# A change to a kernel

A Trainium2 kernel in raw Bass. Each change is traced through the code before it is run; then its result is given, and at the end why.

## The inputs

From the reference program:

~~~python
D_MODEL = 1024
BATCH = 1
SEQ = 256
DEPTH = 2
CHUNK = 64
EPS = 1e-6
NEG_INF = -1e30
HEAD_DIM = 64
N_Q_HEADS = 8
N_KV_HEADS = 2
Q_WIDTH = N_Q_HEADS * HEAD_DIM
KV_WIDTH = N_KV_HEADS * HEAD_DIM
WINDOW = 128
WINDOW_CHUNKS = WINDOW // CHUNK
ROPE_THETA = 500000.0
ROT_DIM = HEAD_DIM // 4
LRU_WIDTH = D_MODEL // 2
LRU_BLOCKS = 8
LRU_BLOCK = LRU_WIDTH // LRU_BLOCKS
CONV_WIDTH = 4
LRU_C = 8.0
IN_SPLITS = (Q_WIDTH, Q_WIDTH + KV_WIDTH, Q_WIDTH + 2 * KV_WIDTH, Q_WIDTH + 2 * KV_WIDTH + LRU_WIDTH)
IN_WIDTH = Q_WIDTH + 2 * KV_WIDTH + 2 * LRU_WIDTH
MIX_WIDTH = Q_WIDTH + LRU_WIDTH
SSM_GROUP = 16
SSM_GROUPS = D_MODEL // SSM_GROUP
SSM_STATE = 64
DT_MIN = 0.001
DT_MAX = 0.1
N_GROUPS = 4
EXPERTS_PER_GROUP = 4
N_EXPERTS = N_GROUPS * EXPERTS_PER_GROUP
TOP_K = 2
D_FF_EXPERT = 512
N_AB = (DEPTH + 1) // 2
N_C = DEPTH // 2
kernel_name = "hybrid_swa_rglru_s5_hmoe_block"
~~~

The reference program's inputs, by name, type and shape:

~~~text
x: float32 [1, 256, 1024]
c: float32 [1, 1024]
positions: int32 [1, 256]
ada_w: float32 [2, 1024, 6144]
ada_b: float32 [2, 6144]
norm_mix_g: float32 [2, 1024]
norm_ffn_g: float32 [2, 1024]
ab_w_in: float32 [1, 1024, 1792]
ab_sinks: float32 [1, 8]
ab_conv_w: float32 [1, 4, 512]
ab_conv_b: float32 [1, 512]
ab_gate_a_w: float32 [1, 8, 64, 64]
ab_gate_a_b: float32 [1, 512]
ab_gate_x_w: float32 [1, 8, 64, 64]
ab_gate_x_b: float32 [1, 512]
ab_lambda: float32 [1, 512]
ab_w_out: float32 [1, 1024, 1024]
s5_a_re: float32 [1, 64, 64]
s5_a_im: float32 [1, 64, 64]
s5_log_dt: float32 [1, 64]
s5_b_re: float32 [1, 64, 64, 16]
s5_b_im: float32 [1, 64, 64, 16]
s5_c_re: float32 [1, 64, 16, 64]
s5_c_im: float32 [1, 64, 16, 64]
s5_d: float32 [1, 64, 16]
s5_glu_w: float32 [1, 1024, 2048]
s5_glu_b: float32 [1, 2048]
moe_wg: float32 [2, 1024, 4]
moe_bg: float32 [2, 4]
moe_we: float32 [2, 1024, 4, 4]
moe_be: float32 [2, 4, 4]
moe_w1: float32 [2, 16, 1024, 512]
moe_w3: float32 [2, 16, 1024, 512]
moe_w2: float32 [2, 16, 512, 1024]
final_g: float32 [1024]
~~~

## The kernel

This version passes the check below. Parts that the changes do not touch are left out, as marked.

~~~python
from contextlib import ExitStack
import concourse.bass as bass
from concourse import mybir
F32 = mybir.dt.float32
I32 = mybir.dt.int32
ALU = mybir.AluOpType
ACT = mybir.ActivationFunctionType
AX = mybir.AxisListType
P = 128
D = 1024
T = 256
NB = T // P
KD = D // P
HALF = 512
CHUNK = 64
HEAD = 64
NQ, NKV = 8, 2
# ... lines 18 to 23 left out
NG, EPG = 4, 4
FF = 512
KF = FF // P
# ... lines 27 to 29 left out
STATE, CH = 64, 16
NQT = 32
# ... lines 32 to 34 left out
SLOTS = 6
# ... lines 36 to 38 left out
N_WIN, N_WOUT, N_GLU = 4, 2, 4
PER_GROUP = 3 * EPG
N_MOE = NG * PER_GROUP
MOE_BASE = (N_WIN + N_WOUT, N_WIN + N_WOUT + N_MOE + N_GLU)
GLU_BASE = N_WIN + N_WOUT + N_MOE
ORDER = [("w1", 0), ("w3", 0), ("w1", 1), ("w3", 1), ("w2", 0), ("w1", 2), ("w3", 2), ("w2", 1),
         ("w1", 3), ("w3", 3), ("w2", 2), ("w2", 3)]
# ... lines 46 to 52 stand in the diff
PRIMED = dict.fromkeys(('bu_ready', 'q_used', 'yv_ready', 'q_ready', 'bu_used', 'he_ready', 'y_dve', 'mod1_evac', 'over_yg0', 'over_yg1', 'act_ready', 'heT_ready', 'y_act', 'sil_ready'), 1)
PRIMED.update(q_used=2, q_ready=2)
ROWS = {}
# ... lines 56 to 62 left out
class Chain:
    def __init__(self, eng, sem):
        self.eng, self.sem, self.n, self.off = eng, sem, 0, 0
    def link(self, ins):
        ins.then_inc(self.sem, 1)
        self.n += 1
        self.eng.wait_ge(self.sem, self.off + self.n)
# ... lines 70 to 74 left out
def build(nc, a, out):
    ctx = ExitStack()
    with ctx:
        def sb(name, shape, dt=F32):
            return ctx.enter_context(nc.sbuf_tensor(name, shape, dt))
        sems = {}
        def S(name):
            if name not in sems:
                sems[name] = ctx.enter_context(nc.semaphore(name))
            return sems[name]
# ... lines 85 to 88 left out
        yg = sb("yg", [P, NG, D])
# ... lines 90 to 92 left out
        before = sb("before", [P, P])
        slot_no = sb("slot_no", [P, P])
# ... lines 95 to 102 left out
        rt = sb("rt", [P, 320])
        rti = sb("rti", [P, 2 + NG], I32)
        slot_hi = sb("slot_hi", [P, P])
        half_of = sb("half_of", [P, 2])
        work = sb("work", [P, WORK])
        PS = ctx.enter_context(nc.psum_tensor("PS", [P, 8, HALF], F32))
        bank = [PS[:, i, :] for i in range(8)]
# ... lines 110 to 138 left out
        assert o <= WORK - 4 * NQT * 16, o
        mixT = yg[:, 0:2, :].rearrange("p a (k t) -> p (a k) t", t=T)
        lr_r = yg[:, 2, :].rearrange("p (k t) -> p k t", t=T)
        lr_i = yg[:, 3, :].rearrange("p (k t) -> p k t", t=T)
# ... lines 143 to 149 left out
        pick = w3(o, NB, NG + 1, P); o += NB * (NG + 1) * P
        sil = w3(o, HALF); o += HALF
        he = w3(o, HALF); o += HALF
# ... lines 153 to 159 stand in the diff
        hg = hT[:, 0:4, :].rearrange("p k t -> p (k t)").rearrange("p (k s) -> p k s", s=P)
        pickT = hT[:, 4:8, :].rearrange("p k t -> p (k t)").rearrange("p (g t) -> p g t", t=T)
        o = T0
        BT = w3(o, 2, KD, P); o += 2 * KD * P
        CT = w3(o, 2, KD, P); o += 2 * KD * P
        s5c = w3(o, 5, NQT); o += 5 * NQT
        E = w3(o, 4, NQT, 16)
        Bl = w3(o, 2, NQT, CH)
        s5i = w3(o + 2 * NQT * CH, 3, P)
        o += 4 * NQT * 16
# ... lines 170 to 172 left out
        bt1 = w3(o, NQT, CH); o += NQT * CH
        bt2 = w3(o, NQT, CH); o += NQT * CH
# ... lines 175 to 193 left out
        def col(name, k):
            at, n = ROWS[name]
# ... lines 196 to 198 left out
        def loaded(eng, n, i=None):
            v = 16 * (n // SLOTS + 1)
            eng.wait_ge(S(f"loaded{n % SLOTS}"), v if i is None else v + i * (16 * PER_GROUP // SLOTS))
        def u3(n, c=HALF):
            return ring[:, n % SLOTS, :].rearrange("p (k c) -> p k c", c=c)
        ada_v = a["ada_w"].rearrange("l (k p) n -> l p k n", p=P)
# ... lines 205 to 209 left out
        def moe_src(L, w, e):
            return moe_v[w][L, :, e, :, :]
        block = ctx.enter_context(nc.Block())
        @block.sync
        def _(sp_):
# ... lines 215 to 218 left out
            def free_slot(n):
                m = n - SLOTS
                if m < 0:
                    return
                if m in reader:
                    sp_.wait_ge(S(reader[m][0]), reader[m][1])
                else:
                    L = int(m >= MOE_BASE[1])
                    w, e = ORDER[(m - MOE_BASE[L]) % PER_GROUP]
                    sp_.wait_ge(S(signal[w]), 16 * L + EPG * ((m - MOE_BASE[L]) // PER_GROUP) + e + 1)
            def send(n, src, c, width):
                free_slot(n)
                sp_.dma_start(u3(n, c)[:, :, 0:width], src).then_inc(S(f"loaded{n % SLOTS}"), 16)
            def send_expert(L, j, group):
                w, e = ORDER[j]
# ... lines 234 to 255 stand in the diff
                for j in range(SLOTS):
                    free_slot(n0 + j)
                    send_expert(L, j, 0)
                with sp_.Fori(0, NG - 1) as i:
                    for half in range(2):
                        for j in range(SLOTS):
                            w, e = ORDER[j + (0 if half == 0 else SLOTS)]
                            sp_.wait_ge(S(signal[w]), 16 * L + e + 1 + i * EPG)
                            send_expert(L, j + (SLOTS if half == 0 else 0), i + half)
                for j in range(SLOTS, PER_GROUP):
                    free_slot(n0 + (NG - 1) * PER_GROUP + j)
                    send_expert(L, j, NG - 1)
                sp_.wait_ge(S("over_known"), L + 1)
# ... lines 269 to 279 stand in the diff
                        send(GLU_BASE + j, glu[:, :, q * HALF:(q + 1) * HALF], HALF, HALF)
            for b in range(NB):
                sp_.wait_ge(S("out_ready"), b + 1)
                sp_.dma_start(out[0, b * P:(b + 1) * P, :], xhat[:, b, :]).then_inc(S("out_stored"), 16)
            sp_.wait_ge(S("out_stored"), 16 * NB)
        @block.gpsimd
        def _(pool):
# ... lines 287 to 291 left out
            def ada_load(h, j, wait):
                L, r = h
                if wait is not None:
                    pool.wait_ge(S("gemv_done"), wait)
                u, kh = r // 2, r % 2
                pool.dma_start(aring[:, j % ASLOTS, :].rearrange("p (k c) -> p k c", c=HALF),
                               ada_v[L, :, kh * 4:kh * 4 + 4, u * HALF:(u + 1) * HALF]).then_inc(
# ... lines 299 to 311 left out
            g.memset(half_of[64:P, 1:2], 0.0).then_inc(S("consts_ready"), 1)
# ... lines 313 to 349 left out
            with pool.Fori(0, NG) as i:
                for j in range(6):
                    u, kh = j // 2, j % 2
                    pool.wait_ge(S("gemv_done"), A_HALVES + j - ASLOTS + 1 + i * 6)
# ... lines 354 to 382 left out
        def _(act):
            s = nc.scalar
            for name in ('act_ready', 'heT_ready', 'y_act', 'sil_ready'):
                act.sem_inc(S(name), PRIMED[name])
# ... lines 387 to 393 left out
            for name, (at, n) in ROWS.items():
                dst = rows[at:at + n, :]
# ... lines 396 to 401 left out
                act.dma_start(dst, src).then_inc(S("rows_in"), 16)
# ... lines 403 to 407 left out
            for L in range(2):
# ... lines 409 to 412 left out
                act.dma_start(rb[:, L, NG:], a["moe_be"][L:L + 1].rearrange("l g e -> l (g e)").to_broadcast(
                    [P, NG * EPG])).then_inc(S("small_in"), 16)
            s5_rows = a["s5_a_re"][0].rearrange("(q g) p -> q (g p)", g=2)
            s.dma_start(s5i[0:NQT, 0, :], s5_rows).then_inc(S("s5_in"), 16)
            s.dma_start(s5i[0:NQT, 1, :], a["s5_a_im"][0].rearrange("(q g) p -> q (g p)", g=2)).then_inc(S("s5_in"), 16)
            s.dma_start(s5i[0:NQT, 2, 0:2], a["s5_log_dt"][0].rearrange("(q g) -> q g", g=2)).then_inc(S("s5_in"), 16)
# ... lines 419 to 448 left out
            s.activation(rope[:, 4:6, :], rope[:, 2:4, :], ACT.Sin).then_inc(S("rope_ready"), 1)
# ... lines 450 to 466 left out
            s.activation(qT[:, :, :], PS[:, 4:6, :].rearrange("p b (j t) -> p (b j) t", j=2), ACT.Copy).then_inc(
# ... lines 468 to 500 left out
            for j in range(LT):
                last = s.activation(lr_u[:, j, :], lr_r[:, j, :], ACT.Exp, scale=sp[:, 3, j:j + 1])
# ... lines 503 to 507 left out
            for v, name in enumerate(("s5_c_re", "s5_c_im")):
                for u in range(2):
                    s.dma_start(Cn[:, v, :, u * 64:(u + 1) * 64],
                                a[name][0].rearrange("(k g) c p -> (g c) k p", k=KD)).then_inc(S("cn_in"), 16)
# ... lines 512 to 521 stand in the diff
                    s.activation(BT[:, v, hf * 4:hf * 4 + 4, :], bank[4 + hf].rearrange("p (k n) -> p k n", n=P),
                                 ACT.Copy).then_inc(S("bt_evac"), 1)
            for w in range(2):
                for hf in range(2):
                    act.wait_ge(S("ct_ps"), 2 * w + hf + 1)
                    for u in range(2):
                        pr_ = slice(u * 64, u * 64 + 64)
                        dst = CT[pr_, w, hf * 4:hf * 4 + 4, :].rearrange("p k (q g c) -> p (k q) g c", g=2, c=CH)[:, :, u, :]
                        src = bank[6][pr_, :].rearrange("p (k g c) -> p k g c", g=2, c=CH)[:, :, u, :]
                        s.activation(dst, src, ACT.Copy, scale=-1.0 if w else 1.0).then_inc(S("ct_evac"), 1)
            def ffn(L):
                n = 2 * L + 1
# ... lines 534 to 542 stand in the diff
                    for k in range(0, 4):
                        last = s.activation(hg[:, k, :], bank[0][:, k * P:(k + 1) * P], ACT.Identity,
# ... lines 545 to 547 left out
                with act.Fori(0, NG) as i:
# ... lines 549 to 552 left out
                    def he_t(e):
                        act.wait_ge(S("heT_ps"), 16 * L + 4 * i + e + 1)
                        s.activation(heT[:, :], bank[6], ACT.Copy).then_inc(S("heT_ready"), 1)
# ... lines 556 to 564 left out
                    act.wait_ge(S("y_ps"), 16 * L + 4 * i + 4)
                    s.activation(yg[:, bass.ds(i, 1), 0:HALF], bank[4].unsqueeze(1), ACT.Identity, scale=gcur[:, EPG:EPG + 1]).then_inc(
                        S("y_act"), 1)
                gate_row(n)
                act.wait_ge(S("over_known"), L + 1)
# ... lines 570 to 576 stand in the diff
            ffn(0)
            norm(2)
# ... lines 579 to 590 left out
            with act.Fori(0, KD // 2) as kk:
# ... lines 592 to 606 left out
            act.dma_start(fing, a["final_g"].rearrange("(o n) -> o n", o=1).to_broadcast([P, D])).then_inc(S("fg_in"), 16)
            norm(4)
        @block.vector
        def _(dve):
            v = nc.vector
            for name in ('yv_ready', 'q_ready', 'bu_used', 'he_ready', 'y_dve', 'mod1_evac', 'over_yg0', 'over_yg1'):
                dve.sem_inc(S(name), PRIMED[name])
# ... lines 614 to 618 left out
            def fold(r, w, done):
                u, kh = r // 2 % 3, r % 2
                if kh:
                    dve.wait_ge(S("gemv_done"), done)
                for kk in range(4):
                    k = kh * 4 + kk
                    if k == 0:
                        ins = v.tensor_scalar(acc[:, u, :], w[:, kk, :], condc[:, k:k + 1], None, ALU.mult)
                    else:
                        ins = v.scalar_tensor_tensor(acc[:, u, :], w[:, kk, :], condc[:, k:k + 1], acc[:, u, :],
                                                     ALU.mult, ALU.add)
                    if kk < 3:
                        link(ins)
                    else:
                        ins.then_inc(S("gemv_done"), 1)
            def gemv0(lo, hi):
                for r in range(lo, hi):
# ... lines 636 to 644 stand in the diff
            def reduce_angle(src, turns, lo, hi):
                link(v.tensor_scalar(turns, src, 1.0 / (2 * PI), MAGIC, ALU.mult, ALU.add))
# ... lines 647 to 654 left out
            def norm(n):
# ... lines 656 to 660 left out
                v.tensor_scalar(stat[:, 2:4], stat[:, 0:2], 1.0 / D, EPS, ALU.mult, ALU.add).then_inc(S("var_ready"), 1)
# ... lines 662 to 679 left out
            at, n = ROWS["lam"]
# ... lines 681 to 696 left out
            def mod_scale(n, done=True):
                L, sec = n // 2, (SC_M if n % 2 == 0 else SC_F)
                at = ROWS[("mix0", "ffn0", "mix1", "ffn1")[n]][0]
# ... lines 700 to 804 left out
            def residual(n, waits, psum):
# ... lines 806 to 812 left out
                        last = v.tensor_tensor(x[:, b, h * HALF:(h + 1) * HALF], x[:, b, h * HALF:(h + 1) * HALF],
                                               tmp[:, h, :], ALU.add)
# ... lines 815 to 821 stand in the diff
            link(v.tensor_tensor(h2(5), h2(0), dtb, ALU.mult))
# ... lines 823 to 829 stand in the diff
            link(v.tensor_scalar(R[q, 12, :], R[q, 12, :], -1.0, None, ALU.add))
            tt(14, 0, 0, ALU.mult)
            tt(15, 1, 1, ALU.mult)
            tt(14, 14, 15, ALU.add)
            link(v.reciprocal(R[q, 14, :], R[q, 14, :]))
# ... lines 835 to 841 left out
            v.tensor_tensor(R[q, 11, :], R[q, 16, :], R[q, 14, :], ALU.mult).then_inc(S("s5_rows"), 1)
            dve.wait_ge(S("s5_cols_ps"), 1)
            link(v.tensor_copy(s5c[:, :, :], bank[6][:, 0:5 * NQT].rearrange("p (r q) -> p r q", r=5)))
            cb = lambda r: s5c[:, r, :].unsqueeze(2).to_broadcast([P, NQT, CH])
            dve.wait_ge(S("tables_zero"), 2)
            for w, (s1, s2, op) in enumerate(((0, 1, ALU.subtract), (1, 0, ALU.add))):
                link(v.tensor_tensor(bt1[:, :, :], Bl[:, s1, :, :], cb(3), ALU.mult))
                link(v.tensor_tensor(bt2[:, :, :], Bl[:, s2, :, :], cb(4), ALU.mult))
                for u in range(2):
                    pr_ = slice(u * 64, u * 64 + 64)
                    dst = Bp[pr_, w].rearrange("p k (q g c) -> p (k q) g c", g=2, c=CH)[:, :, u, :]
                    v.tensor_tensor(dst, bt1[pr_, :, :], bt2[pr_, :, :], op).then_inc(S("bp_ready"), 1)
# ... lines 854 to 856 left out
            def ffn(L):
# ... lines 858 to 866 left out
                r8 = lambda o: rt[:, o:o + 8].rearrange("p (b g) -> p b g", b=NB)
# ... lines 868 to 872 left out
                def first_max(val, mx, oh, key):
                    link(v.tensor_reduce(mx, val, AX.X, ALU.max))
                    link(v.tensor_tensor(oh, val, bc(mx), ALU.is_equal))
                    link(v.tensor_tensor(oh, oh, prio, ALU.mult))
                    link(v.tensor_reduce(key, oh, AX.X, ALU.max))
                    link(v.tensor_tensor(oh, oh, bc(key), ALU.is_equal))
                oh = r8(48)
                first_max(lg4, r2(40), oh, r2(42))
                v.tensor_tensor(r8(56), lg4, bc(r2(40)), ALU.subtract).then_inc(S("lg_ready"), 1)
                le = lg[:, :, NG:].rearrange("p b (g e) -> p b g e", g=NG)
                sel = rt[:, 96:128].rearrange("p (b g e) -> p b g e", b=NB, g=NG)
                link(v.tensor_tensor(sel, le, oh.unsqueeze(3).to_broadcast([P, NB, NG, EPG]), ALU.mult))
                les = r8(128)
                link(v.tensor_reduce(les, sel.rearrange("p b g e -> p b e g"), AX.X, ALU.add))
                oh1, oh2 = r8(136), r8(144)
                first_max(les, r2(80), oh1, r2(42))
# ... lines 889 to 897 stand in the diff
                link(v.tensor_tensor(r2(90), r2(88), r2(86), ALU.mult))
                gt = r8(160)
                link(v.tensor_tensor(gt, oh1, bc(r2(88)), ALU.mult))
                link(v.tensor_tensor(oh2, oh2, bc(r2(90)), ALU.mult))
                v.tensor_tensor(gt, gt, oh2, ALU.add).then_inc(S("gates_ready"), 1)
# ... lines 903 to 927 stand in the diff
                link(v.tensor_scalar(ov[:, :, 1], rk, float(P), None, ALU.is_equal))
                for g_ in range(NG):
                    last = v.tensor_scalar(r8(200)[:, :, g_], oh[:, :, g_], float(g_), None, ALU.mult)
                link(last)
                link(v.tensor_reduce(r2(208), r8(200), AX.X, ALU.add))
                v.tensor_tensor(ov[:, :, 1], ov[:, :, 1], r2(208), ALU.mult).then_inc(S("ov_ready"), 1)
                dve.wait_ge(S("gsl_ps"), L + 1)
                link(v.tensor_copy(gsl[:, :, 0:EPG], bank[5][:, 16:16 + 20].rearrange("p (g e) -> p g e", e=EPG)))
                v.tensor_copy(rti[:, 0:2], bank[5][:, 40:42]).then_inc(S("over_known"), 1)
                dve.wait_ge(S("over_known"), L + 1)
                def hg_evac(i):
                    dve.wait_ge(S("gathered"), 10 * L + 2 + 2 * i)
                    for k in range(4, KD):
                        last = v.tensor_scalar(hg[:, k, :], bank[2][:, (k - 4) * P:(k - 3) * P],
# ... lines 942 to 944 left out
                n0 = MOE_BASE[L]
                per = 1 + (18 if L == 0 else 0)
                with dve.Fori(0, NG) as i:
# ... lines 948 to 952 left out
                    for e in range(EPG):
                        dve.wait_ge(S("sil_ready"), 1 + 16 * L + 4 * i + e + 1)
                        dve.wait_ge(S("b_ps"), 16 * L + 4 * i + e + 1)
                        if e or L:
                            dve.wait_ge(S("heT_ps"), 16 * L + 4 * i + e)
# ... lines 958 to 966 left out
                    dve.wait_ge(S("y_ps"), 16 * L + 4 * i + 4)
# ... lines 968 to 982 left out
                v.tensor_copy(pickT[:, :, :], PS[:, 0:2, :].rearrange("p c (g t) -> p (c g) t", t=T)).then_inc(
# ... lines 984 to 995 left out
                n_over = dve.value_load(rti[0:1, 0:1], min_val=0, max_val=T)
                with dve.If(n_over > 0):
                    oc = Chain(dve, S(f"over_order{L}"))
                    oc.link(v.memset(yg[:, 0, :], 0.0))
                    with dve.Fori(0, EPG) as e:
                        oc.enter(e, 1)
                        dve.wait_ge(S(f"over_sil{L}"), e + 1)
# ... lines 1003 to 1016 stand in the diff
                                                    ALU.mult))
# ... lines 1018 to 1026 left out
            with dve.Fori(0, KD // 2) as kk:
                ch.enter(kk, per)
                for m, j in ((0, 0), (0, 1), (1, 0), (1, 1)):
                    n = 4 * kk + 2 * m + j
                    bre = PS[:, 2 * j:2 * j + 2, 0:T]
# ... lines 1032 to 1076 left out
        def _(pe):
            mm = nc.tensor.matmul
            for name in ('bu_ready', 'q_used'):
                pe.sem_inc(S(name), PRIMED[name])
            def tr(dst, src, n=P):
                return nc.tensor.transpose(dst, src, ident[0:n, 0:n])
# ... lines 1083 to 1086 left out
            tr(bank[2][:, 0:KD], crow, KD).then_inc(S("c_ps"), 1)
# ... lines 1088 to 1090 left out
            tr(bank[1][:, 6 * KD:12 * KD], brow[:, 1, :], 6 * KD).then_inc(S("cols_ps"), 1)
# ... lines 1092 to 1098 left out
            def mod0(lo, hi):
                if lo:
                    pe.wait_ge(S("mod_cols"), 1)
                for u in range(lo, hi):
                    pe.wait_ge(S("gemv_done"), 2 * u + 2)
# ... lines 1104 to 1140 left out
            for j in range(LT):
                at = 768 + j * P
# ... lines 1143 to 1149 left out
            for j in range(LT):
                at = 1280 + j * P
# ... lines 1152 to 1175 left out
            for b in range(NB):
                n_k = P * (b + 1)
                for i in range(4):
                    for r in range(2):
                        h = 2 * i + r
                        if b == 0:
                            dst = PS[:, r, i * P:(i + 1) * P]
                        else:
                            dst = PS[:, (4, 2)[r] + i // 2, (i % 2) * T:(i % 2 + 1) * T]
# ... lines 1185 to 1200 left out
            def weigh(f):
                b, part = pieces[f]
                pe.wait_ge(S("pT_ready"), f + 1)
                for m, (hh, kb) in enumerate(part):
                    r, i = hh // 4, hh % 4
                    h = 2 * i + r
                    at = (NQ + NKV) * HEAD + (h // 4) * HEAD
# ... lines 1208 to 1230 left out
            for b in range(NB):
                for h in range(2):
# ... lines 1233 to 1241 left out
                    if (b, h) == (0, 1):
                        pe.wait_ge(S("bp_ready"), 4)
                        for v_ in range(2):
                            for hf in range(2):
                                if v_:
                                    pe.wait_ge(S("bt_evac"), 1 + hf)
                                for kk in range(4):
                                    last = tr(bank[4 + hf][:, kk * P:(kk + 1) * P], Bp[:, v_, hf * 4 + kk, :])
                                last.then_inc(S("bt_ps"), 1)
            pe.wait_ge(S("cn_in"), 64)
            for v_ in range(2):
                for hf in range(2):
                    if v_ or hf:
                        pe.wait_ge(S("ct_evac"), 2 * (2 * v_ + hf))
                    for kk in range(4):
                        last = tr(bank[6][:, kk * P:(kk + 1) * P], Cn[:, v_, hf * 4 + kk, :])
                    last.then_inc(S("ct_ps"), 1)
# ... lines 1259 to 1264 stand in the diff
                turn_x(n)
                hT_ready(n)
                if L == 0:
                    pe.wait_ge(S("small_in"), 16 * 9)
                for b in range(NB):
                    for k in range(KD):
                        last = mm(bank[4][:, b * 20:b * 20 + 20], hT[:, k, b * P:(b + 1) * P], wr_sb[:, L, k, :],
# ... lines 1272 to 1274 left out
                oh = rt[:, 48:56].rearrange("p (b g) -> p b g", b=NB)
                mm(bank[5][:, 0:4], before[:, :], oh[:, 0, :], start=True, stop=True)
                mm(bank[5][:, 4:8], before[:, :], oh[:, 1, :], start=True, stop=False)
                mm(bank[5][:, 4:8], ones[:, :], oh[:, 0, :], start=False, stop=True)
# ... lines 1279 to 1292 left out
                def gather(i):
                    for k in range(KD):
                        for b in range(NB):
                            last = mm(bank[2 * (k // 4)][:, (k % 4) * P:(k % 4 + 1) * P],
                                      xhat[:, b, k * P:(k + 1) * P], pick[:, b, i, :], start=b == 0, stop=b == NB - 1)
# ... lines 1298 to 1300 left out
                with pe.Fori(0, NG) as i:
                    e0 = 16 * L + 4 * i
                    def up(e, narrow):
# ... lines 1304 to 1306 left out
                        for w, sem, last_reader, bk in (("w1", "a_ps", "sil_ready", 0), ("w3", "b_ps", "he_ready", 2)):
                            j = AT[(w, e)]
# ... lines 1309 to 1350 stand in the diff
                            up(0, narrow)
                            up(1, narrow)
                            down(0, narrow)
                            up(2, narrow)
                            down(1, narrow)
                            up(3, narrow)
                            down(2, narrow)
# ... lines 1358 to 1360 left out
                            down(3, narrow)
                    if L == 0:
                        pe.wait_ge(S("gemv_done"), A_HALVES + 6 + 6 * i)
                        pe.wait_ge(S("mod_cols"), 2)
# ... lines 1365 to 1370 stand in the diff
                pe.wait_ge(S("hg_dve"), 5 * L + 5)
                for g in range(NG):
                    for b in range(NB):
                        last = tr(bank[g // 2][:, (g % 2) * T + b * P:(g % 2) * T + (b + 1) * P], pick[:, b, g, :])
# ... lines 1375 to 1379 left out
                for b in range(NB):
                    for h in range(2):
                        for g in range(NG):
# ... lines 1383 to 1422 stand in the diff
            gate_row(2)
            pe.wait_ge(S("grow_ready"), 3)
            hT_ready(2)
            def bu(k, m, j):
                if j == 0:
                    pe.wait_ge(S("cur_ready"), k + 1)
                for q4 in (2 * j, 2 * j + 1):
                    pp = slice(32 * q4, 32 * q4 + 32)
                    for w in range(2):
                        last = mm(PS[:, q4, w * T:(w + 1) * T], bcur[pp, m, w, :], ucur[pp, m, :], start=True, stop=True)
# ... lines 1433 to 1435 left out
            with pe.Fori(0, KD // 2) as kk:
# ... lines 1437 to 1451 left out
            for h in range(2):
                for part in range(2):
# ... lines 1454 to 1456 left out
                    for b in range(NB):
                        dst = bank[4 * h + 2 * part + b]
# ... lines 1459 to 1479 left out
~~~

## The check

Each version is built for the chip and then run in the instruction-level simulator with its race detector on. The run must end, and the outputs must be finite and agree with the reference within bounds. A version can fail by a data race, a semaphore race, a deadlock, NaN or inf, wrong values, a read of memory that it has not written, or a refusal by the build. The simulator fills memory that was never written with NaN and refuses most reads of bytes that still belong to an earlier tile.

## Change 1, to the kernel above

~~~diff
--- before.py
+++ after.py
@@ -46,7 +46,7 @@
 AT = {key: n for n, key in enumerate(ORDER)}
 A_HALVES = 24
 A_UNITS = 12
-RING_ADA = (0, 1, 4, 5)
+RING_ADA = {0: (4, 0), 1: (5, 0), 2: (3, 0), 4: (4, 1), 5: (5, 1)}
 A_HALF0 = [2 * u + kh for u in range(A_UNITS) if u not in RING_ADA for kh in range(2)]
 GEMV_OF = (2, 1, 2, 1)
 SH_M, SC_M, G_M, SH_F, SC_F, G_F = range(6)
@@ -153,7 +153,7 @@
         heT = w3(o, HALF); o += HALF
         gsl = w3(o, NG + 1, EPG + 2); o += (NG + 1) * (EPG + 2)
         gcur = w3(o, EPG + 2); o += EPG + 2
-        slotv = heT.rearrange("p (g s) -> p g s", g=NG)
+        slotv = [heT[:, g * P:(g + 1) * P] for g in range(NG)] + [he[:, 0:P]]
         Et = w3(o, 2, NQT * 8); o += 2 * NQT * 8
         Ew = w3(o, 5, NQT); o += 5 * NQT
         assert o <= T0, o
@@ -234,22 +234,22 @@
                 sp_.dma_start(u3(MOE_BASE[L] + j, D if w == "w2" else FF), moe_src(L, w, group * EPG + e)).then_inc(
                     S(f"loaded{(MOE_BASE[L] + j) % SLOTS}"), 16)
             def send_ada(u):
-                sp_.dma_start(u3(N_WIN + u % 2), ada_v[0, :, :, u * HALF:(u + 1) * HALF]).then_inc(
-                    S(f"ada_ring{u % 2}"), 16)
+                slot = RING_ADA[u][0]
+                sp_.dma_start(u3(slot), ada_v[0, :, :, u * HALF:(u + 1) * HALF]).then_inc(S(f"ada_ring{slot}"), 16)
             win = a["ab_w_in"][0].rearrange("(k p) n -> p k n", p=P)
-            for u in RING_ADA[0:2]:
+            for u in (0, 1, 2):
                 send_ada(u)
             for j in range(N_WIN):
                 w = min(HALF, IN_W - j * HALF)
+                if j == 3:
+                    sp_.wait_ge(S("gemv_done"), 2)
+                    send_ada(4)
+                    sp_.wait_ge(S("gemv_done"), 6)
                 send(j, win[:, :, j * HALF:j * HALF + w], HALF, w)
-                if j == 1:
-                    sp_.wait_ge(S("gemv_done"), 5)
-                elif j > 1:
-                    sp_.wait_ge(S("gemv_done"), 2 * j)
-                    send_ada(RING_ADA[j])
+            send_ada(5)
             wout = a["ab_w_out"][0].rearrange("(k p) n -> p k n", p=P)
             for j in range(N_WOUT):
-                sp_.wait_ge(S("gemv_done"), 2 * RING_ADA[2 + j] + 2)
+                sp_.wait_ge(S("gemv_done"), 2 * (4 + j) + 2)
                 send(N_WIN + j, wout[:, :, j * HALF:(j + 1) * HALF], HALF, HALF)
             for L in range(2):
                 n0 = MOE_BASE[L]
@@ -269,11 +269,13 @@
                 n_over = sp_.value_load(rti[0:1, 0:1], min_val=0, max_val=T)
                 grp = sp_.value_load(rti[0:1, 1:2], min_val=0, max_val=MAXG)
                 with sp_.If(n_over > 0):
-                    with sp_.Fori(0, EPG) as e:
-                        for j, w in enumerate(("w1", "w3", "w2")):
-                            sp_.wait_ge(S(f"over_used{L}"), e * 3 + (j + 1))
+                    with sp_.Fori(0, EPG // 2) as ee:
+                        for j in range(SLOTS):
+                            w = ("w1", "w3", "w2")[j % 3]
+                            sp_.wait_ge(S(f"over_used{L}"), ee * SLOTS + (j + 1))
                             cw = D if w == "w2" else FF
-                            sp_.dma_start(u3(j, cw), moe_src(L, w, grp * EPG + e)).then_inc(S(f"over_in{L}_{j}"), 16)
+                            sp_.dma_start(u3(j, cw), moe_src(L, w, grp * EPG + ee * 2 + j // 3)).then_inc(
+                                S(f"over_in{L}_{j}"), 16)
                 if L == 0:
                     glu = a["s5_glu_w"][0].rearrange("(k p) n -> p k n", p=P)
                     for j, q in enumerate((0, 2, 1, 3)):
@@ -512,10 +514,10 @@
             act.wait_ge(S("s5_in"), 16 * 5)
             act.wait_ge(S("pv_done"), 6)
             R = s5r
-            s.activation(R[0:NQT, 4, 0:2], s5i[0:NQT, 2, 0:2], ACT.Exp).then_inc(S("dt_ready"), 1)
+            s.activation(R[0:NQT, 4, 0:2], s5i[0:NQT, 2, 0:2], ACT.Exp).then_inc(S("s5_act"), 1)
             act.wait_ge(S("s5_th"), 1)
             s.activation(R[0:NQT, 7, :], R[0:NQT, 5, :], ACT.Exp)
-            s.activation(R[0:NQT, 8:10, :], R[0:NQT, 10:12, :], ACT.Sin).then_inc(S("s5_trig"), 1)
+            s.activation(R[0:NQT, 8:10, :], R[0:NQT, 10:12, :], ACT.Sin).then_inc(S("s5_act"), 1)
             for v in range(2):
                 for hf in range(2):
                     act.wait_ge(S("bt_ps"), 2 * v + hf + 1)
@@ -534,9 +536,9 @@
                 norm(n)
                 modulate(n)
                 act.wait_ge(S("lg_ready"), L + 1)
-                s.activation(rt[:, 64:64 + 8], rt[:, 56:56 + 8], ACT.Exp).then_inc(S("eg_ready"), 1)
+                s.activation(rt[:, 64:64 + 8], rt[:, 56:56 + 8], ACT.Exp).then_inc(S("exp_ready"), 1)
                 act.wait_ge(S("l2_ready"), L + 1)
-                s.activation(rt[:, 86:88], rt[:, 84:86], ACT.Exp).then_inc(S("e2_ready"), 1)
+                s.activation(rt[:, 86:88], rt[:, 84:86], ACT.Exp).then_inc(S("exp_ready"), 1)
                 n0 = MOE_BASE[L]
                 def hg_evac(i):
                     act.wait_ge(S("gathered"), 10 * L + 1 + 2 * i)
@@ -570,7 +572,7 @@
                 n_over = act.value_load(rti[0:1, 0:1], min_val=0, max_val=T)
                 with act.If(n_over > 0):
                     with act.Fori(0, EPG) as e:
-                        act.wait_ge(S(f"over_used{L}"), e * 3 + 5)
+                        act.wait_ge(S(f"over_used{L}"), e * 3 + SLOTS + 2)
                         s.activation(sil[:, :], bank[0], ACT.Silu).then_inc(S(f"over_sil{L}"), 1)
                         act.wait_ge(S(f"over_heT{L}"), e + 1)
                         s.activation(heT[:, :], bank[6], ACT.Copy).then_inc(S(f"over_hT{L}"), 1)
@@ -636,9 +638,9 @@
                     if r % 2 == 0 and r // 2 >= 3:
                         dve.wait_ge(S("mod_ps"), r // 2 - 2)
                     if r // 2 in RING_ADA:
-                        at = RING_ADA.index(r // 2)
-                        dve.wait_ge(S(f"ada_ring{at % 2}"), 16 * (at // 2 + 1))
-                        fold(r, u3(N_WIN + at % 2)[:, 4 * (r % 2):4 * (r % 2) + 4, :], r)
+                        slot, turn = RING_ADA[r // 2]
+                        dve.wait_ge(S(f"ada_ring{slot}"), 16 * (turn + 1))
+                        fold(r, u3(slot)[:, 4 * (r % 2):4 * (r % 2) + 4, :], r)
                     else:
                         j = A_HALF0.index(r)
                         gemv(r, j, 16 * (j // ASLOTS + 1), r)
@@ -815,7 +817,7 @@
                 return last
             R = s5r
             q = slice(0, NQT)
-            dve.wait_ge(S("dt_ready"), 1)
+            dve.wait_ge(S("s5_act"), 1)
             dtb = R[q, 4, 0:2].unsqueeze(2).to_broadcast([NQT, 2, STATE])
             h2 = lambda r: R[q, r, :].rearrange("q (g p) -> q g p", g=2)
             link(v.tensor_copy(R[q, 0:2, :], s5i[q, 0:2, :]))
@@ -823,7 +825,7 @@
             link(v.tensor_tensor(h2(6), h2(1), dtb, ALU.mult))
             reduce_angle(R[q, 6, :], R[q, 12, :], R[q, 10, :], R[q, 11, :])
             v.tensor_scalar(R[q, 10, :], R[q, 10, :], -1.0, PI / 2, ALU.mult, ALU.add).then_inc(S("s5_th"), 1)
-            dve.wait_ge(S("s5_trig"), 1)
+            dve.wait_ge(S("s5_act"), 2)
             tt = lambda d, s1, s2, op: link(v.tensor_tensor(R[q, d, :], R[q, s1, :], R[q, s2, :], op))
             tt(12, 7, 8, ALU.mult)
             tt(13, 7, 9, ALU.mult)
@@ -889,9 +891,9 @@
                 link(v.scalar_tensor_tensor(rt[:, 152:160], rt[:, 136:144], -1e30, rt[:, 128:136], ALU.mult, ALU.add))
                 first_max(r8(152), r2(82), oh2, r2(42))
                 v.tensor_tensor(r2(84), r2(82), r2(80), ALU.subtract).then_inc(S("l2_ready"), 1)
-                dve.wait_ge(S("eg_ready"), L + 1)
+                dve.wait_ge(S("exp_ready"), 2 * L + 1)
                 link(v.tensor_reduce(r2(88), r8(64), AX.X, ALU.add))
-                dve.wait_ge(S("e2_ready"), L + 1)
+                dve.wait_ge(S("exp_ready"), 2 * L + 2)
                 link(v.tensor_scalar(r2(90), r2(86), 1.0, None, ALU.add))
                 link(v.tensor_tensor(r2(88), r2(88), r2(90), ALU.mult))
                 link(v.reciprocal(r2(88), r2(88)))
@@ -903,25 +905,25 @@
                 dve.wait_ge(S("gates_ready"), L + 1)
                 dve.wait_ge(S("rank_ps"), L + 1)
                 rk = r2(168)
-                nar = rt[:, 212:216]
-                link(v.tensor_scalar(nar, bank[5][:, 8:12], 64.5, None, ALU.is_lt))
-                v.tensor_copy(rti[:, 2:2 + NG], nar)
+                nar = rt[:, 212:217]
+                v.tensor_scalar(nar[:, 0:NG], bank[5][:, 8:12], 64.5, None, ALU.is_lt)
+                link(v.tensor_reduce(rt[:, 218:219], bank[5][:, 8:12], AX.X, ALU.max))
+                link(v.tensor_scalar(nar[:, NG:], rt[:, 218:219], P + 64.5, None, ALU.is_lt))
+                v.tensor_copy(rti[:, 2:2 + NG], nar[:, 0:NG])
                 for w in range(2):
-                    v.tensor_scalar(gsl[:, 0:NG, EPG + w], nar, half_of[:, w:w + 1], 1.0, ALU.mult, ALU.add)
-                link(v.tensor_scalar(rt[:, 216:220], nar, -1.0, None, ALU.mult))
-                for g_ in range(NG):
-                    last = v.scalar_tensor_tensor(slotv[:, g_, :], slot_hi[:, :], rt[:, 216 + g_:217 + g_],
-                                                  slot_no[:, :], ALU.mult, ALU.add)
+                    v.tensor_scalar(gsl[:, :, EPG + w], nar, half_of[:, w:w + 1], 1.0, ALU.mult, ALU.add)
+                link(v.tensor_scalar(rt[:, 220:225], nar, -1.0, None, ALU.mult))
+                for g_ in range(NG + 1):
+                    last = v.scalar_tensor_tensor(slotv[g_], slot_hi[:, :], rt[:, 220 + g_:221 + g_], slot_no[:, :],
+                                                  ALU.mult, ALU.add)
                 link(last)
-                link(v.tensor_tensor(r8(176), oh, bank[5][:, 0:8].rearrange("p (b g) -> p b g", b=NB), ALU.mult))
-                link(v.tensor_reduce(rk, r8(176), AX.X, ALU.add))
                 for b in range(NB):
                     for g_ in range(NG):
-                        v.tensor_scalar(pick[:, b, g_, :], slotv[:, g_, :], rt[:, 168 + b:169 + b], oh[:, b, g_:g_ + 1],
+                        v.tensor_scalar(pick[:, b, g_, :], slotv[g_], rt[:, 168 + b:169 + b], oh[:, b, g_:g_ + 1],
                                         ALU.is_equal, ALU.mult)
                 link(v.tensor_scalar(r2(170), rk, -float(P), None, ALU.add))
                 for b in range(NB):
-                    last = v.tensor_scalar(pick[:, b, NG, :], slot_no[:, :], rt[:, 170 + b:171 + b], None, ALU.is_equal)
+                    last = v.tensor_scalar(pick[:, b, NG, :], slotv[NG], rt[:, 170 + b:171 + b], None, ALU.is_equal)
                 last.then_inc(S("pick_ready"), 1)
                 ov = rt[:, 192:196].rearrange("p (b n) -> p b n", b=NB)
                 link(v.tensor_scalar(ov[:, :, 0], rk, float(P), None, ALU.is_ge))
@@ -1003,14 +1005,17 @@
                         oc.link(v.tensor_copy(gcur[:, 0:1], gsl[:, NG, bass.ds(e, 1)]))
                         v.scalar_tensor_tensor(he[:, :], sil[:, :], gcur[:, 0:1], bank[2], ALU.mult,
                                                ALU.mult).then_inc(S(f"over_he{L}"), 1)
-                        dve.wait_ge(S(f"over_used{L}"), e * 3 + 6)
-                        v.tensor_tensor(yg[:, 0, :], yg[:, 0, :], PS[:, 4:6, :].rearrange("p b n -> p (b n)"),
-                                        ALU.add).then_inc(S(f"over_yg{L}"), 1)
+                        dve.wait_ge(S(f"over_used{L}"), e * 3 + SLOTS + 3)
+                        for h in range(2):
+                            last = v.scalar_tensor_tensor(yg[:, 0, h * HALF:(h + 1) * HALF], bank[4 + h],
+                                                          gsl[:, NG, EPG + h:EPG + h + 1],
+                                                          yg[:, 0, h * HALF:(h + 1) * HALF], ALU.mult, ALU.add)
+                        last.then_inc(S(f"over_yg{L}"), 1)
                         dve.wait_ge(S(f"over_yg{L}"), 1 + e + 1)
                     oc.leave(EPG)
-                    dve.wait_ge(S(f"over_pT{L}"), 1)
-                    v.tensor_copy(pickT[:, 0, :], bank[6][:, 0:T]).then_inc(S(f"over_pick{L}"), 1)
-                    dve.wait_ge(S(f"over_sc{L}"), 1)
+                    dve.wait_ge(S(f"over_heT{L}"), EPG + 1)
+                    v.tensor_copy(pickT[:, 0, :], bank[6][:, 0:T]).then_inc(S(f"over_he{L}"), 1)
+                    dve.wait_ge(S(f"over_heT{L}"), EPG + 2)
                     for b in range(NB):
                         for h in range(2):
                             oc.link(v.tensor_tensor(tmp[:, h, :], bank[2 * b + h], grow[:, h * HALF:(h + 1) * HALF],
@@ -1259,6 +1264,29 @@
             pe.wait_ge(S("bt_evac"), 4)
             pe.wait_ge(S("ct_evac"), 8)
             pe.wait_ge(S("x_new"), 1)
+            def product_up(dst, w, narrow):
+                for k in range(KD):
+                    if narrow:
+                        for u in range(2):
+                            last = mm(dst[64 * u:64 * u + 64, 0:256], hg[:, k, 0:64], w[:, k, 256 * u:256 * u + 256],
+                                      start=k == 0, stop=k == KD - 1)
+                    else:
+                        last = mm(dst, hg[:, k, :], w[:, k, :], start=k == 0, stop=k == KD - 1)
+                return last
+            def turn_he(narrow):
+                for c4 in range(2 if narrow else 4):
+                    last = tr(bank[6][:, c4 * P:(c4 + 1) * P], he[:, c4 * P:(c4 + 1) * P])
+                return last
+            def product_down(w, narrow, start, stop):
+                steps = [(h, c4) for h in range(2) for c4 in range(KF)]
+                if narrow:
+                    steps = [(h, c4) for c4 in range(KF) for h in range(2)]
+                for h, c4 in steps:
+                    at = (c4 % 2) * P + (c4 // 2) * 64 if narrow else c4 * P
+                    dst = bank[4 + h][64 * h:64 * h + 64, :] if narrow else bank[4 + h]
+                    last = mm(dst, heT[:, at:at + (64 if narrow else P)], w[:, c4, h * HALF:(h + 1) * HALF],
+                              start=start and c4 == 0, stop=stop and c4 == KF - 1)
+                return last
             def ffn(L):
                 n = 2 * L + 1
                 n0 = MOE_BASE[L]
@@ -1309,42 +1337,18 @@
                             loaded(pe, n0 + j, i)
                             if e >= 1 or L == 1:
                                 pe.wait_ge(S(last_reader), e0 + e - 1 + PRIMED.get(last_reader, 0))
-                            for k in range(KD):
-                                if narrow:
-                                    for u in range(2):
-                                        last = mm(bank[bk + e % 2][64 * u:64 * u + 64, 0:256], hg[:, k, 0:64],
-                                                  u3(n0 + j)[:, k, 256 * u:256 * u + 256], start=k == 0,
-                                                  stop=k == KD - 1)
-                                else:
-                                    last = mm(bank[bk + e % 2], hg[:, k, :], u3(n0 + j)[:, k, :], start=k == 0,
-                                              stop=k == KD - 1)
-                            last.then_inc(S(sem), 1)
+                            product_up(bank[bk + e % 2], u3(n0 + j), narrow).then_inc(S(sem), 1)
                     def down(e, narrow):
                         pe.wait_ge(S("he_ready"), 1 + e0 + e + 1)
                         pe.wait_ge(S("heT_ready"), 1 + e0 + e)
-                        for c4 in range(2 if narrow else 4):
-                            last = tr(bank[6][:, c4 * P:(c4 + 1) * P], he[:, c4 * P:(c4 + 1) * P])
-                        last.then_inc(S("heT_ps"), 1)
+                        turn_he(narrow).then_inc(S("heT_ps"), 1)
                         j = AT[("w2", e)]
                         loaded(pe, n0 + j, i)
                         pe.wait_ge(S("heT_ready"), 1 + e0 + e + 1)
                         if e == 0:
                             pe.wait_ge(S("y_act"), 1 + NG * L + i)
                             pe.wait_ge(S("y_dve"), 1 + NG * L + i)
-                        if narrow:
-                            for c4 in range(KF):
-                                at = (c4 % 2) * P + (c4 // 2) * 64
-                                for h in range(2):
-                                    last = mm(bank[4 + h][64 * h:64 * h + 64, :], heT[:, at:at + 64],
-                                              u3(n0 + j, D)[:, c4, h * HALF:(h + 1) * HALF],
-                                              start=e == 0 and c4 == 0, stop=e == EPG - 1 and c4 == KF - 1)
-                        else:
-                            for h in range(2):
-                                for c4 in range(KF):
-                                    last = mm(bank[4 + h], heT[:, c4 * P:(c4 + 1) * P],
-                                              u3(n0 + j, D)[:, c4, h * HALF:(h + 1) * HALF],
-                                              start=e == 0 and c4 == 0, stop=e == EPG - 1 and c4 == KF - 1)
-                        last.then_inc(S("y_ps"), 1)
+                        product_down(u3(n0 + j, D), narrow, e == 0, e == EPG - 1).then_inc(S("y_ps"), 1)
                     is_narrow = pe.value_load(rti[0:1, bass.ds(i + 2, 1)], min_val=0, max_val=1)
                     for narrow, branch in ((True, is_narrow > 0), (False, is_narrow < 1)):
                         with pe.If(branch):
@@ -1365,6 +1369,10 @@
                         pe.wait_ge(S("mod1_evac"), 1 + i)
                         for u in range(3):
                             mod_cols(u, 64 + 4 * u)
+                pe.wait_ge(S("over_known"), L + 1)
+                n_over = pe.value_load(rti[0:1, 0:1], min_val=0, max_val=T)
+                for _ in range(SLOTS):
+                    pe.sem_inc(S(f"over_used{L}"), 1)
                 pe.wait_ge(S("he_ready"), 1 + 16 * L + 16)
                 pe.wait_ge(S("sil_ready"), 1 + 16 * L + 16)
                 pe.wait_ge(S("hg_act"), 5 * L + 5)
@@ -1383,40 +1391,34 @@
                             last = mm(bank[2 * b + h], pickT[:, g, b * P:(b + 1) * P],
                                       yg[:, g, h * HALF:(h + 1) * HALF], start=g == 0, stop=g == NG - 1)
                         last.then_inc(S("sc_ps"), 1)
-                pe.wait_ge(S("over_known"), L + 1)
-                n_over = pe.value_load(rti[0:1, 0:1], min_val=0, max_val=T)
                 with pe.If(n_over > 0):
                     pe.wait_ge(S("x_main"), L + 1)
-                    for _ in range(3):
-                        pe.sem_inc(S(f"over_used{L}"), 1)
-                    with pe.Fori(0, EPG) as e:
-                        for j in range(2):
-                            pe.wait_ge(S(f"over_in{L}_{j}"), 16 * (e + 1))
-                            for k in range(KD):
-                                last = mm(bank[2 * j], hg[:, k, :], u3(j)[:, k, :], start=k == 0, stop=k == KD - 1)
-                            last.then_inc(S(f"over_used{L}"), 1)
-                        pe.wait_ge(S(f"over_he{L}"), e + 1)
-                        for c4 in range(4):
-                            last = tr(bank[6][:, c4 * P:(c4 + 1) * P], he[:, c4 * P:(c4 + 1) * P])
-                        last.then_inc(S(f"over_heT{L}"), 1)
-                        pe.wait_ge(S(f"over_hT{L}"), e + 1)
-                        pe.wait_ge(S(f"over_yg{L}"), 1 + e)
-                        pe.wait_ge(S(f"over_in{L}_2"), 16 * (e + 1))
-                        for h in range(2):
-                            for c4 in range(KF):
-                                last = mm(bank[4 + h], heT[:, c4 * P:(c4 + 1) * P],
-                                          u3(2, D)[:, c4, h * HALF:(h + 1) * HALF], start=c4 == 0, stop=c4 == KF - 1)
-                        last.then_inc(S(f"over_used{L}"), 1)
+                    for narrow, branch in ((True, n_over < 65), (False, n_over > 64)):
+                        with pe.If(branch):
+                            with pe.Fori(0, EPG // 2) as ee:
+                                for u in range(2):
+                                    e = ee * 2 + u
+                                    for j in range(2):
+                                        pe.wait_ge(S(f"over_in{L}_{3 * u + j}"), 16 * (ee + 1))
+                                        product_up(bank[2 * j], u3(3 * u + j), narrow).then_inc(
+                                            S(f"over_used{L}"), 1)
+                                    pe.wait_ge(S(f"over_he{L}"), e + 1)
+                                    turn_he(narrow).then_inc(S(f"over_heT{L}"), 1)
+                                    pe.wait_ge(S(f"over_hT{L}"), e + 1)
+                                    pe.wait_ge(S(f"over_yg{L}"), 1 + e)
+                                    pe.wait_ge(S(f"over_in{L}_{3 * u + 2}"), 16 * (ee + 1))
+                                    product_down(u3(3 * u + 2, D), narrow, True, True).then_inc(
+                                        S(f"over_used{L}"), 1)
                     pe.wait_ge(S(f"over_yg{L}"), 1 + EPG)
                     for b in range(NB):
                         last = tr(bank[6][:, b * P:(b + 1) * P], pick[:, b, NG, :])
-                    last.then_inc(S(f"over_pT{L}"), 1)
-                    pe.wait_ge(S(f"over_pick{L}"), 1)
+                    last.then_inc(S(f"over_heT{L}"), 1)
+                    pe.wait_ge(S(f"over_he{L}"), EPG + 1)
                     for b in range(NB):
                         for h in range(2):
                             last = mm(bank[2 * b + h], pickT[:, 0, b * P:(b + 1) * P],
                                       yg[:, 0, h * HALF:(h + 1) * HALF], start=True, stop=True)
-                    last.then_inc(S(f"over_sc{L}"), 1)
+                    last.then_inc(S(f"over_heT{L}"), 1)
                 pe.wait_ge(S("x_new"), 2 * L + 2)
             ffn(0)
             turn_x(2)
~~~

### Trace

1. Inventory, in diff order.
- `RING_ADA`: tuple becomes a dict of unit to (slot, turn). It touches ring slots 3, 4, 5 and the length of `A_HALF0`.
- `slotv`: a list of four 128-column pieces of `heT` plus `he[:, 0:P]`.
- `send_ada` and the `win`/`wout` order: semaphores `ada_ring3..5` and `gemv_done`.
- Sync overflow loop: six slots, two trips, `over_in{L}_0..5`.
- ACT: `s5_act` replaces `dt_ready`/`s5_trig`, `exp_ready` replaces `eg_ready`/`e2_ready`, and an `over_used` wait is renumbered.
- DVE: `gemv0` ring reads, matching semaphore waits, and the routing block (`nar`, `gsl`, `slotv`, `pick`, `rt` columns).
- DVE overflow: yg update with weights, `over_heT`/`over_he` reuse.
- PE: three helpers, the main loop calling them, `over_used` increments moved ahead of the scatter, overflow branches narrow and wide.

2. Ring staging. Units 0, 1, 2 go to slots 4, 5, 3 and `win` 0..2 go to slots 0..2. At j = 3, `gemv_done` >= 2 means both halves of unit 0 are folded, so unit 4 may enter slot 4. `gemv_done` >= 6 means unit 2 is folded, so `win` 3 may enter slot 3. Unit 5 enters slot 5 after 6, and unit 1 needs only 4. `wout` waits 10 and 12, which are units 4 and 5 folded. DVE waits 16 * (turn + 1): 16 for units 0, 1, 2 and 32 for units 4, 5. These agree.

3. `A_HALF0` shrinks from 16 to 14 entries. The pool lines that size the layer-0 loads are left out, so nothing is concluded there.

4. Merged semaphores. `s5_act` reaches 1 from the first Exp and 2 from the Sin. ACT reaches the Sin only after `s5_th`, which DVE sends after its wait for 1. `exp_ready` takes 2L+1, then 2L+2. The second Exp is issued after `l2_ready`; one FIFO engine makes both increments in order, so the values mean what the waits suppose.

5. Routing block: new columns. `nar` is 212:217, the maximum is at 218, the negated flags are at 220:225. `r8(200)` ends at 208 and `r2(208)` at 210, and `rt` has 320 columns, so there is no overlap. `gsl` has NG + 1 rows and EPG + 2 columns, so the fifth row is legal. `half_of` supplies two per-partition scalars, and `v.tensor_scalar(nar[:, 0:NG], ...)` precedes a linked op on the same FIFO engine.

6. Routing block: removed lines. Two instructions disappear: `link(v.tensor_tensor(r8(176), oh, bank[5][:, 0:8]..., ALU.mult))` and `link(v.tensor_reduce(rk, r8(176), AX.X, ALU.add))`. The second was the writer of `rk = r2(168)`, that is `rt[:, 168:170]`. Does another line write it under the new order? The new block writes 212:217, 218, 220:225, `rti`, `gsl` and `slotv`, then goes straight to the `pick` loops.

7. Could it be written earlier? Its source, the ranks in `bank[5]`, arrives only with `dve.wait_ge(S("rank_ps"), L + 1)`, directly above `rk = r2(168)`. The preceding lines end with `gt = r8(160)`, columns 160:168, which stops one column short. `rt[:, 152:160]` also stops short. After the two deletions, no printed line writes 168 or 169. An unseen clear of `rt` could at best supply a constant, not the ranks.

8. Readers remain. `v.tensor_scalar(pick[:, b, g_, :], slotv[g_], rt[:, 168 + b:169 + b], ...)` uses it as a scalar for each of 2 * 4 picks. `link(v.tensor_scalar(r2(170), rk, -float(P), None, ALU.add))` carries it to 170:172 for the fifth pick, and `ov` compares it with P. At L = 0 these are the first reads, of bytes that were never written: NaN fill. An equality with NaN would leave `pick` empty, and the add would leave NaN in `rt`. This failure needs no particular schedule.

9. Fifth `slotv`. `he[:, 0:P]` is written by DVE before its read in `pick`, then overwritten by DVE's own expert products. At L = 1, PE's last reads of `he` in layer 0 are covered, because DVE waited for the later y products. That access closes.

10. Overflow counts, assuming the branch is taken. PE adds six to `over_used`. Sync at ee = 0 needs 1..6. At ee = 1, j = 0 needs 7, which is w1 of expert 0 done, and j = 5 needs 12, w2 of expert 1. ACT waits e*3 + 8 (both up products) and DVE e*3 + 9. `over_heT` gets four transposes, then 5 and 6; `over_he` gets four, then 5. The counts match.

11. Overflow, narrow form. The down product fills rows 64h..64h+63 of bank 4+h, and `gsl[:, NG, EPG + h]` is meant to weight the other rows out, as in the main path. Those rows hold earlier finite products. The up layout (two 64-row blocks, 256 columns) and `at = (c4 % 2) * P + (c4 // 2) * 64` agree.

12. Moved `over_used` increments. Previously `x_main` came first; now `pe.sem_inc` follows only `over_known` and the group loop. Ring slots are still read by the last group's matmuls. The Trainium skill's PSUM page says a sequencer-only increment waits for earlier instructions to be dispatched, not completed. Sync can then refill slots 0..5 while a matmul of the last group is in flight, since no wait on its `y_ps` stands between. This is a possible data race, but only where `n_over > 0`, and later than step 8.

13. Weighing. Ring staging, merged semaphores and overflow counts close. The early `over_used` release is a risk after the expert loop. The missing writer of `rt[:, 168:170]` is met first, in layer 0's routing, on every schedule. The forecast is a read of never-written memory. The nearest alternatives are the same fault reported as NaN, or, if unseen code clears `rt`, wrong values from constant ranks.

Verdict before the run: it reads memory that it has not written, or goes out of bounds (chance of passing: 3 in 100).

### Result

The version read memory that it had not written, or went out of bounds.

~~~text
RuntimeError: Attempt to read data for sbuf tensor rt (id: 24) accessed memory that's uninitialized
~~~

## Trying a fix

Steps 6 to 8 found this fault: the uninitialized read of `rt` is that of `rt[:, 168:170]`, whose only writer was deleted. A repair must supply the linked rank product and its reduction before the `pick` loops. Step 12's early release gets the missing `y_ps` wait.

~~~diff
--- before.py
+++ after.py
@@ -918,4 +918,6 @@
                                                   ALU.mult, ALU.add)
                 link(last)
+                link(v.tensor_tensor(r8(176), oh, bank[5][:, 0:8].rearrange("p (b g) -> p b g", b=NB), ALU.mult))
+                link(v.tensor_reduce(rk, r8(176), AX.X, ALU.add))
                 for b in range(NB):
                     for g_ in range(NG):
@@ -1372,4 +1374,5 @@
                 pe.wait_ge(S("over_known"), L + 1)
                 n_over = pe.value_load(rti[0:1, 0:1], min_val=0, max_val=T)
+                pe.wait_ge(S("y_ps"), 16 * L + 16)
                 for _ in range(SLOTS):
                     pe.sem_inc(S(f"over_used{L}"), 1)
~~~

The product fills columns 176:184 and the reduction fills 168:170 before every reader, clear of the new columns. The added wait reaches 16L+16, the count of down products, so the last expert matmuls have finished before the ring slots are released, and it waits for nothing later. The left-out pool lines for the shorter `A_HALF0`, the earlier write of `he` and the narrow overflow remain unproved, but their printed counts agree, so a pass is likely. Chance of passing: 85 in 100.

The patched version passed the check.

The pass confirms that the two restored instructions supply the ranks; the patched version was not run on a chip. The patch cures the fault and keeps the change. The `y_ps` wait was never tested alone. PE makes it also where `n_over` is zero, and the release still precedes the scatter. "whose only writer was deleted" holds for the printed lines; beyond them it is a guess.

## Why change 1 failed

The rule that decides the case, that a read of memory never written is refused, comes from the check; the missing writer follows from the code. Before the change, the linked reduce filled the columns ahead of the `pick` loops, and `link` made DVE wait for it.

A chip would be harmed too (not run): `pick` would compare slot numbers with whatever those columns held, so tokens would be gathered to wrong slots.

The trace in hindsight. The forecast was right, by the right cause. Steps 6 to 8 decided it. Step 7 left open an unseen clear of `rt`; the message speaks against one ahead of the refused read. Step 3 rested on left-out pool lines, and step 11 partly on values of `half_of` not printed in full. The hazard of step 12 follows from the code, and the patched version closes it with a `y_ps` wait. The failing run stopped at the missing ranks, and no run tried that release without the wait, so no run shows that race.

To carry over. When a block is rewritten and lines are deleted, list each column range the deleted lines wrote and find its writer under the new code before the first remaining reader. A produced value left with no printed reader, as the ranks in `bank[5][:, 0:8]` here, is a hint worth following; the `rank_ps` wait alone is none, since it still stands before the reads of `bank[5][:, 8:12]`.
